# A change to a kernel

A Trainium2 kernel in Tile. Each change is traced through the code before it is run; then its result is given, and at the end why.

## The inputs

From the reference program:

~~~python
D_MODEL = 1024
BATCH = 1
SEQ = 1024
DEPTH = 2
DEC_BATCH = 1
DEC_SEQ = 32
PAST_LEN = 256
CHUNK = 64
N_MIXERS = 2
N_SGU_LAYERS = (DEPTH + 1) // 2
N_POOL_LAYERS = DEPTH // 2
D_SGU = 2 * D_MODEL
SGU_GROUPS = 8
SGU_GROUP_DIM = D_SGU // SGU_GROUPS
SGU_LEN = 128
POOL_WINDOWS = (2, 4, 8, 16)
POOL_GROUPS = len(POOL_WINDOWS)
POOL_GROUP_DIM = D_MODEL // POOL_GROUPS
POOL_MAX_W = max(POOL_WINDOWS)
POOL_STATE = POOL_MAX_W - 1
D_FF = 4 * D_MODEL
N_MOD = 6
EPS = 1e-6
kernel_name = "hybrid_sgu_pool_stream_encoder_step"
_drawn_inputs = setup_inputs
def setup_inputs(seed: int = 0) -> dict:
    key = jax.random.key(seed)
    ks = jax.random.split(key, 20)
    f32 = jnp.float32
    nrm = lambda k, shape, s=1.0: (jax.random.normal(k, shape, f32) * s)
    return {
        "x_prompt": nrm(ks[0], (BATCH, SEQ, D_MODEL)),
        "x_sample": nrm(ks[1], (DEC_BATCH, DEC_SEQ, D_MODEL)),
        "cache_pool": nrm(ks[2], (N_POOL_LAYERS, DEC_BATCH, POOL_STATE, D_MODEL)),
        "c_prompt": nrm(ks[3], (BATCH, D_MODEL)),
        "c_sample": nrm(ks[4], (DEC_BATCH, D_MODEL)),
        "g_norm": 1.0 + nrm(ks[5], (DEPTH, 4, D_MODEL), 0.05),
        "w_ada": nrm(ks[6], (DEPTH, D_MODEL, N_MOD * D_MODEL), 0.5 * D_MODEL ** -0.5),
        "b_ada": nrm(ks[7], (DEPTH, N_MOD * D_MODEL), 0.02),
        "sgu_w_in": nrm(ks[8], (N_SGU_LAYERS, D_MODEL, 2 * D_SGU), D_MODEL ** -0.5),
        "sgu_g_v": 1.0 + nrm(ks[9], (N_SGU_LAYERS, D_SGU), 0.05),
        "sgu_w_s": nrm(ks[10], (N_SGU_LAYERS, SGU_GROUPS, SGU_LEN, SGU_LEN), SGU_LEN ** -0.5),
        "sgu_b_s": 1.0 + nrm(ks[11], (N_SGU_LAYERS, SGU_GROUPS, SGU_LEN), 0.1),
        "sgu_w_out": nrm(ks[12], (N_SGU_LAYERS, D_SGU, D_MODEL), D_SGU ** -0.5),
        "pool_w_grp": nrm(ks[13], (N_POOL_LAYERS, POOL_GROUPS, POOL_GROUP_DIM, POOL_GROUP_DIM), POOL_GROUP_DIM ** -0.5),
        "pool_scale": 1.0 + nrm(ks[14], (N_POOL_LAYERS, D_MODEL), 0.1),
        "ffn_w_up": nrm(ks[15], (DEPTH, D_MODEL, D_FF), D_MODEL ** -0.5),
        "ffn_w_down": nrm(ks[16], (DEPTH, D_FF, D_MODEL), D_FF ** -0.5),
    }
def setup_inputs(seed=0):
    import zlib
    import numpy as np
    out = dict(_drawn_inputs(seed))
    spreads = {}
    factors = {}
    for name, (base, spread) in spreads.items():
        noise = np.random.default_rng([zlib.crc32(name.encode()), seed]).standard_normal(out[name].shape)
        drawn = base * np.exp(spread * noise) if base else spread * noise
        out[name] = __import__('jax').numpy.asarray(drawn.astype(out[name].dtype))
    for name, factor in factors.items():
        out[name] = (out[name] * factor).astype(out[name].dtype)
    return out
~~~

## The kernel

This version passes the check below. Parts that the changes do not touch are left out, as marked.

~~~python
from collections import deque
from contextlib import ExitStack
import concourse.bass as bass
import concourse.tile as tile
from concourse import mybir
from concourse.masks import make_identity
from concourse._compat import with_exitstack
F32 = mybir.dt.float32
F32R = mybir.dt.float32r
AF = mybir.ActivationFunctionType
ALU = mybir.AluOpType
AX = mybir.AxisListType
P = 128
D = 1024
KB = D // P
SEQ = 1024
DEC = 32
SGU = 2048
FF = 4096
EPS = 1e-6
HALO = 16
NV = 2
TILES = [(0, 384, 0), (384, 384, 0), (768, 256, DEC)]
NT = len(TILES)
W_SLOTS = 16
RAW_SLOTS = 3
WINDOWS = (2, 4, 8, 16)
@with_exitstack
def tile_stream_encoder_step(
    ctx: ExitStack,
    tc: tile.TileContext,
    x_prompt,
# ... lines 33 to 40 left out
    sgu_g_v,
    sgu_w_s,
    sgu_b_s,
    sgu_w_out,
    pool_w_grp,
    pool_scale,
    ffn_w_up,
    ffn_w_down,
    y_prompt,
    y_sample,
    state_pool_prompt,
    state_sgu_sample,
    state_pool_sample,
):
    nc = tc.nc
    act = nc.scalar.activation
    mm = nc.tensor.matmul
    time = {"pe": 0.0, "dve": 0.0}
    def tick(us):
        time["pe"] += us
        time["dve"] = max(time["dve"], time["pe"] - 4.0)
    def on_dve(op, fixed, rate):
        def run(out, *args, **kw):
            n = 1
            for k in out.shape[1:]:
                n *= k
            time["dve"] += fixed + n / rate
            return op(out, *args, **kw)
        return run
    tt = on_dve(nc.vector.tensor_tensor, 0.16, 930.0)
    stt = on_dve(nc.vector.scalar_tensor_tensor, 0.16, 840.0)
    ts = on_dve(nc.vector.tensor_scalar, 0.1, 930.0)
    def pool(name, **kw):
        return ctx.enter_context(tc.tile_pool(name=name, bufs=1, reuse_waits="tile", **kw))
    const = pool("const")
    work = pool("work")
    small = pool("small")
    psum = pool("psum", space=bass.MemoryType.PSUM)
    dram = pool("dram", space=bass.MemoryType.DRAM)
    ncol = [p + s for _, p, s in TILES]
    segs = [
        [(0, p, 0)] + ([(p, s, 1)] if s else []) for _, p, s in TILES
    ]
# ... lines 84 to 95 left out
    vecs = [
        (const if i == 1 else small).tile([P, sum(k for _, k in parts)], F32, name=f"vec{i}")
        for i, parts in enumerate(rows)
    ]
    acc = [const.tile([P, KB, HALO + n], F32, name=f"acc{t}") for t, n in enumerate(ncol)]
    xd = [dram.tile([P, KB, n], F32, name=f"xd{t}") for t, n in enumerate(ncol)]
    vd = dram.tile([SEQ + DEC, SGU], F32, name="vd")
    LAST = [(0, 0, P), (P, 0, P), (ncol[-1] - P, P - DEC, DEC)]
    xsd = dram.tile([DEC, KB, P // DEC, ncol[-1]], F32, name="xsd")
    ident = const.tile([P, P], F32, name="ident")
    make_identity(nc, ident)
    onesr = const.tile([P, P], F32R, name="ones")
    one = work.tile([P, 384], F32, tag="c", bufs=3, name="one")
# ... lines 109 to 111 left out
    squares = small.tile([P, DEC], F32, name="squares")
# ... lines 113 to 119 left out
    inv = small.tile([P, 16], F32, name="inv")
    epsT = small.tile([P, 1], F32, name="eps")
# ... lines 122 to 124 left out
    def A(t, kb, c0=0, w=None):
        w = ncol[t] - c0 if w is None else w
        return acc[t][:, kb, HALO + c0 : HALO + c0 + w]
    def room(part, t, name, dtype=F32):
        return work.tile([P, KB, ncol[t]], dtype, tag=f"h{part}{t}", bufs=1, name=name)
    def ps_up(name):
        return psum.tile([P, 512], F32, tag="pu", bufs=2, name=name)
    def ps_dn(name):
        return psum.tile([P, 512], F32, tag="pd", bufs=3, name=name)
    def ps_ms(name):
        return psum.tile([P, 512], F32, tag="pm", bufs=3, name=name)
    def t_m(name):
        return work.tile([P, 384], F32, tag="m", bufs=3, name=name)
    def t_c(name):
        return work.tile([P, 384], F32, tag="c", bufs=3, name=name)
    def t_st(name):
        return small.tile([P, 4], F32, tag="st", bufs=6, name=name)
    def t_x(name, shape):
        return small.tile(shape, F32, tag="x3", bufs=3, name=name)
    def t_raw(name):
        return work.tile([P, 1024], F32, tag="raw", bufs=RAW_SLOTS, name=name)
    vec_rows = [t_m(f"row{i}") for i in range(3)]
    def load_vectors(queue, i, part):
        at = sum(k for _, k in rows[i][: part.start])
        for ap, k in rows[i][part]:
            queue.dma_start(vec_rows[i][at : at + k, :P], ap)
            at += k
    csil = small.tile([P, KB, NV], F32, name="csil")
    csil32 = work.tile([P, NV, 256], F32, tag="aa", bufs=2, name="csil32").rearrange(
        "p v (k m) -> p (v k) m", m=32
    )[:, 0:KB, :]
    def turn_conditions():
        raw = vec_rows[2]
        nc.vector.memset(csil32, 0.0)
        act(out=raw[0:16, P : 2 * P], in_=raw[0:16, :P], func=AF.Silu)
        act(out=raw[0:16, 2 * P : 2 * P + 1], in_=epsT[0:16, :], func=AF.Abs_reciprocal_sqrt)
        pt = ps_ms("csilT")
        nc.tensor.transpose(pt[:, 0:16], raw[0:16, P : 2 * P], ident[0:16, 0:16])
        nc.vector.tensor_copy(csil, pt[:, 0:16].rearrange("p (v k) -> p k v", v=NV))
        nc.vector.tensor_copy(csil32[:, :, 0:NV], csil)
    def turn_vector(i):
        raw, v = vec_rows[i], vecs[i]
        n = v.shape[1]
        pt = ps_ms("rowT")
        nc.tensor.transpose(pt[:, :n], raw[:n, :P], ident[:n, :n])
        nc.vector.tensor_copy(v, pt[:, :n])
    gT = vecs[0]
# ... lines 172 to 174 left out
    def g_of(l, f):
        return gT[:, (l * 4 + f) * 8 : (l * 4 + f) * 8 + 8]
    ssx = small.tile([P, 9], F32, name="ssx")
    nc.vector.memset(ssx, 1.0)
    shift = small.tile([P, 2, 2, KB, NV], F32, name="shift")
    coef = small.tile([P, 2, 4, NV, KB], F32, name="coef")
    stream = []
    witem = {}
    def add_w(key, ap, shape):
        stream.append(("w", key, ap, shape))
    def add_ada(l, j):
        sl, q = j // 2, j % 2
        ada_last[(l, sl)] = len(stream)
        stream.append(
            (
                "ada",
                (l, sl, q),
                w_ada[l][q * 512 : (q + 1) * 512, sl * 256 : (sl + 1) * 256].rearrange(
# ... lines 193 to 211 left out
    def add_x(b):
        if b < 8:
            ap = x_prompt[0, b * P : (b + 1) * P, :]
        else:
            ap = x_sample[0]
        stream.append(("x", b, ap, None))
    def v_item(p, q):
        return (
            ("v", p, q),
            sgu_w_in[0][q * 256 : (q + 1) * 256, SGU + p * 512 : SGU + (p + 1) * 512].rearrange(
                "(k p) f -> p k f", p=P
            ),
            (2, 512),
        )
    def w_vpiece(p):
        for q in range(4):
            add_w(*v_item(p, q))
# ... lines 229 to 273 left out
    def some_ada(n):
        for _ in range(min(n, len(rest))):
            add, l, j = rest.pop(0)
            add(l, j)
# ... lines 278 to 285 left out
    for j in range(8):
        add_ada(0, j)
    first_ada = len(stream)
    for b in range(6, 9):
        add_x(b)
# ... lines 291 to 300 left out
        w_groups(n)
        if n < 2:
            some_ada(8)
    for n, (l, c, tiles) in enumerate(passes):
        w_chunk(n)
        if l == 0:
            some_ada(12 if len(tiles) > 1 else 4 if c in (4, 5) and tiles == every[:1] else 0)
        elif len(tiles) > 1:
            some_ada(4)
    some_ada(99)
    worder = [s[1] for s in stream if s[0] == "w"]
    wpos = {k: i for i, k in enumerate(worder)}
    wdone = set()
    raws = {}
    loads = {}
    state = {"issued": 0, "next": 0, "raw": 0, "used": 0, "folds": 0, "early": 0}
    deferred = []
    def in_raw(k):
        kind, key = stream[k][:2]
        return kind != "x" and not (kind == "ada" and k < first_ada)
    junk = room("l", NT - 1, "xsq")
    x_room = {}
    x_rows = {}
    def x_place(b):
        if b == 0:
            x_room["x"] = room("h", 1, "x_rows0")
        elif b in (3, 6):
            x_room["x"] = room("h", NT - 1, f"x_rows{b}")
        if b == 5:
            r = work.tile([P, 1024], F32, tag="W", bufs=W_SLOTS, name="x_rows5")
            return r.rearrange("p (k n) -> p k n", n=P)
        if b == 8:
            return junk[:, :, P : 2 * P]
        at = b % 3 * D
        flat = x_room["x"].rearrange("p k n -> p (k n)")
        return flat[:, at : at + D].rearrange("p (k n) -> p k n", n=P)
    def issue():
        while state["issued"] < len(stream):
            k = state["issued"]
            kind, key, ap, shape = stream[k]
            if k < first_ada and (kind == "ada" or key == 5):
                if state["early"] == W_SLOTS // 2:
                    return
                state["early"] += 1
            if in_raw(k):
                if state["raw"] == RAW_SLOTS:
                    return
                state["raw"] += 1
                r = t_raw(f"raw{k}")
            elif kind == "x":
                r = x_place(key)
            else:
                r = work.tile([P, 1024], F32, tag="W", bufs=W_SLOTS, name=f"raw{k}")
            if kind == "x":
                nr = P if key < 8 else DEC
                i = nc.sync.dma_start(
                    r[:nr], ap.rearrange("t (k n) -> t k n", n=P)
                )
            else:
                i = nc.sync.dma_start(r.rearrange("p (a b) -> p a b", a=shape[0]), ap)
            raws[k] = r
            loads[key] = i.ins
            state["issued"] += 1
    def do_w(key, r):
        wh = work.tile([P, 1024], F32R, tag="W", bufs=W_SLOTS, name="wh_" + "_".join(map(str, key)))
        wl = work.tile([P, 1024], F32R, tag="W", bufs=W_SLOTS, name="wl_" + "_".join(map(str, key)))
        act(out=wh, in_=r, func=AF.Copy)
        witem[key] = (wh, wl)
        if key[:2] == ("v", 0):
            def low():
                tt(out=wl, in0=r, in1=wh.bitcast(F32), op=ALU.subtract)
                state["raw"] -= 1
                issue()
            late_lo.append(low)
# ... lines 375 to 396 left out
    def gather(name, parts):
        pa = ps_ms(name)
        for a, x in enumerate(parts):
            n = x.shape[1] * x.shape[2]
# ... lines 401 to 411 left out
    def do_ada_pe(l, sl, q, r):
        if q == 0:
            ada_acc[0] = ps_ms(f"ada{l}_{sl}")
        pa = ada_acc[0]
        for c in range(4):
# ... lines 417 to 428 left out
        nc.vector.transpose(out=s[:, :256], in_=pa[:, :256])
        def fold():
            x = s[:, :256].rearrange("p (h a j) -> p a h j", h=2, a=4)
            pb = gather(f"adat{l}_{sl}", [x[:, a, :, 0:NV] for a in range(4)])
            ada_finish(
                l, sl // 4, 2 * (sl % 4), pb[:, : 2 * NV].rearrange("p (k v) -> p k v", v=NV)
            )
        pe_folds.append(fold)
    def do_ada(l, sl, q, r, w):
        nq = w // 128
        if q == 0:
            aas = [
                work.tile([P, 512], F32, tag="aa", bufs=2, name=f"aa{l}_{sl}_{w}_{i}")
# ... lines 442 to 444 left out
            ada_acc["tiles"] = aas
# ... lines 446 to 459 left out
        if i == 0:
            ada_acc["sums"] = small.tile([P, NV, DEC], F32, tag="sums", bufs=2, name=f"sums{l}_{which}")
        sums = ada_acc["sums"]
        for j, x in enumerate(ada_acc["tiles"]):
            time["dve"] += 0.1 + 512 / 930.0
            nc.vector.transpose(out=r[:, j * 512 : (j + 1) * 512], in_=x)
        nb = w // DEC
        time["dve"] += 0.1 + 2 * w / 930.0
        nc.vector.tensor_reduce(
            out=sums[:, :, i * nb : (i + 1) * nb],
# ... lines 470 to 473 left out
        if i < ns - 1:
            return
        state["folds"] += 1
        def fold():
            state["folds"] -= 1
            x = sums.rearrange("p v (k a) -> p a v k", a=4)
            pa = gather(f"ada{l}_{which}", [x[:, a] for a in range(4)])
            ada_finish(l, which, 0, pa[:, : NV * KB].rearrange("p (v k) -> p k v", v=NV))
        defer(fold, fold_lag[0])
    fold_lag = [3.0]
    def defer(step, us=None):
        at = 0.0 if us is None else max(time["pe"], time["dve"]) + us
        deferred.append((at, step))
    def run_deferred(force=False):
        n = len(deferred)
        while n > 0 and (force or deferred[0][0] <= time["pe"]):
            deferred.pop(0)[1]()
            n -= 1
    def x_squares(b):
        r = x_rows[b]
        nr = P if b < 8 else DEC
        act(
            out=junk[:nr, :, :P],
            in_=r[:nr],
            func=AF.Square,
            accum_out=ssx[:nr, b : b + 1],
        )
    def x_turn(b):
        r = x_rows[b]
        t = min(b // 3, 2)
        c0 = (b - 3 * t) * P
        nr = P if b < 8 else DEC
        for half in range(2):
            pt = ps_ms(f"xT{b}_{half}")
            for i in range(4):
                k = half * 4 + i
                nc.tensor.transpose(
                    pt[:, i * nr : (i + 1) * nr], r[:nr, k, :], ident[:nr, :nr]
                )
            dst = acc[t][:, half * 4 : half * 4 + 4, HALO + c0 : HALO + c0 + nr]
            src = pt[:, : 4 * nr].rearrange("p (a b) -> p a b", a=4)
            if half == 0 or b == 0:
                nc.vector.tensor_copy(dst, src)
            else:
                act(out=dst, in_=src, func=AF.Copy)
    def do_x(b, r):
        x_rows[b] = r
    def stream_ready():
        k = state["next"]
        if k >= len(stream):
            return False
        if stream[k][0] == "w":
            i = wpos[stream[k][1]] - W_SLOTS // 2
            return i < 0 or worder[i] in wdone
        return True
    def stream_step():
        k = state["next"]
        kind, key, ap, shape = stream[k]
        issue()
        run_deferred(force=folds_hold(kind, key))
        r = raws.pop(k)
        if kind == "w":
            do_w(key, r)
        elif kind == "wide":
            do_ada(*key, r, 512)
        elif kind == "ada":
            if k < first_ada:
                do_ada_pe(*key, r)
            else:
                do_ada(*key, r, 256)
        else:
            do_x(key, r)
        state["next"] += 1
        if k < first_ada and (kind == "ada" or key == 5):
            state["early"] -= 1
        if in_raw(k) and not (kind == "w" and key[:2] == ("v", 0)):
            state["raw"] -= 1
        issue()
    def folds_hold(kind, key):
        if kind not in ("ada", "wide"):
            return False
        ns = 4 if kind == "ada" else 2
        return key[2] == 0 and key[1] % ns == 0 and state["folds"] > 1
    def stream_waits():
        kind, key = stream[state["next"]][:2]
        if kind == "w":
            return bool(fillers) and wpos[key] > state["used"] + 5 and time["dve"] > time["pe"] + 1.0
        if folds_hold(kind, key):
            return True
        return kind in ("ada", "wide") and time["dve"] > time["pe"] + 0.5
    def need_w(key):
        state["used"] = max(state["used"], wpos[key])
        while key not in witem:
            assert stream_ready(), key
            stream_step()
        return witem[key]
    def need_ada(l, which):
        k = max(ada_last[(l, which * 4 + i)] for i in range(4))
        while state["next"] <= k:
            assert stream_ready()
            stream_step()
        run_deferred(True)
        run_deferred(True)
    def w_finish(key):
        wdone.add(key)
# ... lines 579 to 581 left out
    def pull(force=False):
        def open_(f):
            return force or gates.get(f[0], 0.0) <= time["pe"]
        if sticky:
            f = sticky[-1]
            if not open_(f):
                return False
            sticky.pop()
        else:
            f = next((f for f in list(fillers)[:2] if open_(f)), None)
            if f is None:
                return False
        try:
            step = next(f[1])
        except StopIteration:
            fillers.remove(f)
            return True
        if step is True:
            sticky.append(f)
        elif step is not False:
            gates[f[0]] = max(time["pe"], time["dve"]) + step
        return True
    def weave(streams=1):
        if streams:
            n = 0
            run_deferred()
            while n < streams and stream_ready() and not stream_waits():
                stream_step()
                n += 1
        while time["dve"] < time["pe"] and fillers:
            if not pull():
                break
    def finish(tag):
        while any(f[0] == tag for f in fillers):
            pull(True)
    def diagonals(t, r0, blk, dg, tag):
        pb = ps_ms(f"pb_{tag}")
        for b, (c0, w) in enumerate(blk):
            act(out=dg[:w, c0 : c0 + w], in_=ident[:w, :w], func=AF.Copy, scale=r0[:w, b : b + 1])
        for b, (c0, w) in enumerate(blk):
            mm(pb[:, c0 : c0 + w], ones[:w, :], dg[:w, c0 : c0 + w], start=True, stop=True)
        return pb
    def roots(r0, ms, q, ss):
        ts(ms, ss, 1.0 / D, EPS, op0=ALU.mult, op1=ALU.add)
        act(out=r0, in_=ms, func=AF.Abs_reciprocal_sqrt)
        tt(out=q, in0=r0, in1=r0, op=ALU.mult)
        stt(out=q, in0=q, scalar=-0.5, in1=ms, op0=ALU.mult, op1=ALU.mult)
        stt(out=r0, in0=q, scalar=1.5, in1=r0, op0=ALU.add, op1=ALU.mult)
    def spread(t, ss, tag, out, dg):
        npr, nsm = TILES[t][1], TILES[t][2]
        blk = [(c * P, P) for c in range(npr // P)] + ([(npr, nsm)] if nsm else [])
        nb = len(blk)
        ms, r0, q = t_st(f"ms_{tag}"), t_st(f"r0_{tag}"), t_st(f"q_{tag}")
        roots(r0[:, :nb], ms[:, :nb], q[:, :nb], ss[:, :nb])
        yield False
        out.append(diagonals(t, r0, blk, dg, tag))
        yield False
    class Stat:
        def __init__(self, t, tag, split=True):
            self.t, self.tag, self.n, self.split = t, tag, ncol[t], split
        def square(self, k, src=None):
# ... lines 643 to 651 left out
            if w == 1:
                for j in [k - 1] if k < 7 else [6, 7] if self.split else [6]:
                    if j == 1 and not self.split:
                        stt(
                            out=sq[:, 0, :],
# ... lines 657 to 670 left out
            if k + w == KB and self.split:
                self.parts = [
                    work.tile([P, 384], F32R, tag=g, bufs=3, name=f"s{g}_{self.tag}") for g in "cm"
# ... lines 674 to 684 left out
        def finish(self, out):
            n = self.n
            yield 1.2
            pn = ps_ms(f"pn_{self.tag}")
            for i, x in enumerate(self.parts):
                mm(pn[:, :n], onesr, x[:, :n], start=i == 0, stop=i == 1)
            tick(0.4)
            q = t_m(f"q_{self.tag}")[:, :n]
            r = work.tile([P, 384], F32, tag="rr", bufs=2, name=f"r_{self.tag}")[:, :n]
# ... lines 694 to 700 left out
    def residual(st, l, cf, tag, out, store=True, stat=True):
# ... lines 702 to 704 left out
        def load(k2):
            xos[k2] = t_x(f"xo_{tag}_{k2}", [P, 2, n])
            nc.sync.dma_start(xos[k2], xd[t][:, 2 * k2 : 2 * k2 + 2, :])
        got = []
        yield from st.finish(got)
# ... lines 710 to 732 left out
        if store:
            nc.sync.dma_start(xd[t], acc[t][:, :, HALO:])
        out.append(st2)
    def modulate(st, l, cf, sh, keep=False):
        t = st.t
        got = []
        yield from st.finish(got)
        yield from apply(t, l, cf, sh, got[0])
    def apply(t, l, cf, sh, r, keep=False):
        if not (keep and t < NT - 1):
            hh[t] = room("h", t, f"hh{l}_{cf}_{t}", F32R)
            hl[t] = room("l", t, f"hl{l}_{cf}_{t}", F32R)
# ... lines 745 to 774 left out
    def first_norm(t):
        n = ncol[t]
        nb = 3
        cp = t_c(f"r_h0_{t}")
        got = []
        yield from spread(t, ssx[:, 3 * t : 3 * t + nb], f"h0_{t}", got, cp)
        act(out=cp[:, :n], in_=got[0][:, :n], func=AF.Copy)
        yield "statistics"
        yield from apply(t, 0, 0, 0, cp, keep=True)
    def scaled(t, ks, c0, w):
        if hh[t] is None:
            hh[t] = room("h", t, f"hx_{t}", F32R)
            hl[t] = room("l", t, f"lx_{t}", F32R)
        for k in ks:
            act(
                out=hh[t][:, k, c0 : c0 + w],
                in_=A(t, k, c0, w),
                func=AF.Copy,
                scale=coef[:, 0, 0, 0, k : k + 1],
            )
        for k in ks:
            stt(
                out=hl[t][:, k, c0 : c0 + w],
                in0=A(t, k, c0, w),
                scalar=coef[:, 0, 0, 0, k : k + 1],
                in1=hh[t][:, k, c0 : c0 + w].bitcast(F32),
                op0=ALU.mult,
                op1=ALU.subtract,
            )
    def full(t):
        cp = t_c(f"r_h0_{t}")
        pb = diagonals(t, rv[:, 3 * t : 3 * t + 3], [(c * P, P) for c in range(3)], cp, f"h0_{t}")
        act(out=cp[:, : ncol[t]], in_=pb[:, : ncol[t]], func=AF.Copy)
        yield False
        yield from apply(t, 0, 0, 0, cp, keep=True)
    def products(ps, n, terms):
        last = len(terms) - 1
        tick(3 * len(terms) * (0.004 + n / 2265.0))
        for i, (wh, wl, rh, rl) in enumerate(terms):
            mm(ps[:, :n], wh, rh, start=i == 0, stop=False)
            mm(ps[:, :n], wh, rl, start=False, stop=False)
            mm(ps[:, :n], wl, rh, start=False, stop=i == last)
    rv = small.tile([P, 9], F32, name="rv")
    rms = small.tile([P, 9, 2], F32, name="rms")
    bias = []
    early_vt = {}
    ssqv = small.tile([P, 9, 4], F32, name="ssqv")
    nc.vector.memset(ssqv, 1.0)
    def v_mm(ps, p, b, ks):
        if b < 8:
            t, c0, m = min(b // 3, 2), (b - 3 * min(b // 3, 2)) * P, P
        else:
            t, c0, m = 2, 256, DEC
        for k in ks:
            wh, wl = need_w(("v", p, k // 2))
            o = (k % 2) * 512
            if b == 8:
                a = hs[k // 4][:, k % 4, :]
                tick(0.46)
                mm(ps[: 2 * m, :], a, wh[:, o : o + 512], start=k == 0, stop=False)
                mm(ps[: 2 * m, :], a, wl[:, o : o + 512], start=False, stop=k == KB - 1)
                if k % 2 == 1:
                    w_finish(("v", p, k // 2))
                continue
            tick(0.69)
            a_h = hh[t][:, k, c0 : c0 + m]
            a_l = hl[t][:, k, c0 : c0 + m]
            mm(ps[:m, :], a_h, wh[:, o : o + 512], start=k == 0, stop=False)
            mm(ps[:m, :], a_h, wl[:, o : o + 512], start=False, stop=False)
            mm(ps[:m, :], a_l, wh[:, o : o + 512], start=False, stop=k == KB - 1)
    def v_end(ps, p, b):
        m = P if b < 8 else DEC
        vt = early_vt.pop(b) if p == 0 and b in early_vt else t_x(f"vt{p}_{b}", [P, 512])
        z = ps
        if p == 0 and b < 3:
            tt(out=vt, in0=vt, in1=bias[0], op=ALU.add)
            z = vt
            ps = bias[1]
        elif p == 0 and b < 6:
            stt(out=vt, in0=ps, scalar=rv[:, b : b + 1], in1=bias[0], op0=ALU.mult, op1=ALU.add)
            z = vt
        elif b == 8:
            act(out=vt[:m, :], in_=ps[m : 2 * m, :], func=AF.Copy)
            tt(out=vt[:m, :], in0=vt[:m, :], in1=ps[:m, :], op=ALU.add)
            z = vt
        act(out=vt[:m, :], in_=z[:m, :], func=AF.Gelu_apprx_tanh)
        act(out=ps[:m, :], in_=vt[:m, :], func=AF.Square, accum_out=ssqv[:m, b, p : p + 1])
        nc.sync.dma_start(vd[b * P : b * P + m, p * 512 : (p + 1) * 512], vt[:m, :])
    def statistics(h):
        while next(h) != "statistics":
            pass
    def stream_to(kind, key):
        k = max(i for i, s in enumerate(stream) if s[0] == kind and s[1] == key)
        while state["next"] <= k:
            stream_step()
        run_deferred()
    early_ps = [(ps_dn if b < 3 else ps_up)(f"pv0_{b}") for b in range(5)]
    h2 = first_norm(NT - 1)
    def early_mm(bs, ks, second):
        for b in bs:
            t, c0 = b // 3, b % 3 * P
            for k in ks:
                wh, wl = witem[("v", 0, k // 2)]
                tick(0.23 if second else 0.46)
                a_h, a_l = hh[t][:, k, c0 : c0 + P], hl[t][:, k, c0 : c0 + P]
                w = slice(k % 2 * 512, k % 2 * 512 + 512)
                for a in (a_h,) if second else (a_h, a_l):
                    mm(
                        early_ps[b],
                        a,
                        (wl if second else wh)[:, w],
                        start=k == 0 and a is a_h and not second,
                        stop=k == KB - 1 and second,
                    )
    def early_end(bs):
        for b in bs:
            v_end(early_ps[b], 0, b)
    def slice_(sl):
        stream_to("ada", (0, sl, 1))
    def fold():
        pe_folds.pop(0)()
    def weights(p, q):
        stream_to("w", ("v", p, q))
    def shift_products():
        x = shift[:, 0, 0, :, 0]
        parts_of_shift = small.tile([P, KB, 2], F32R, name="parts_of_shift")
        act(out=parts_of_shift[:, :, 0], in_=x, func=AF.Copy)
        tt(
            out=parts_of_shift[:, :, 1],
            in0=x,
            in1=parts_of_shift[:, :, 0].bitcast(F32),
            op=ALU.subtract,
        )
        prow = ps_dn("prow")
        for k in range(KB):
            for w in witem[("v", 0, k // 2)]:
                mm(
                    prow[0:2, :],
                    parts_of_shift[:, k, :],
                    w[:, k % 2 * 512 : k % 2 * 512 + 512],
                    start=k == 0 and w is witem[("v", 0, 0)][0],
                    stop=k == KB - 1 and w is witem[("v", 0, 3)][1],
                )
        row = work.tile([P, 512], F32, tag="aa", bufs=2, name="shift_row")
        act(out=row[0:2, :], in_=prow[0:2, :], func=AF.Copy)
        return row, prow
    def spread_shift(got):
        row, prow = got
        pbias = ps_dn("pbias")
        mm(pbias, ones[0:2, :], row[0:2, :], start=True, stop=True)
        bias.append(work.tile([P, 512], F32, tag="aa", bufs=2, name="shift_rows"))
        act(out=bias[0], in_=pbias, func=AF.Copy)
        bias.append(prow)
    def early_read(b):
        vt = early_vt[b] = t_x(f"vt0_{b}", [P, 512])
        act(out=vt, in_=early_ps[b], func=AF.Copy, scale=rv[:, b : b + 1])
    def roots_of(t):
        c = slice(3 * t, 3 * t + 3)
        roots(rv[:, c], rms[:, c, 0], rms[:, c, 1], ssx[:, c])
    front, rear = (0, 1, 2), (3, 4, 5)
    fresh = onesr.unsqueeze(1).broadcast_to([P, 4, P])
    def warm(n):
        for _ in range(n):
            mm(early_ps[4].rearrange("p (a b) -> p a b", a=4), onesr, fresh, start=True, stop=True)
    with tc.manual_schedule():
# ... lines 940 to 945 left out
        turn_conditions()
        stream_to("x", 0)
        x_turn(0)
        turn_vector(0)
        turn_vector(1)
        slice_(4)
        warm(3)
        x_squares(0)
        fold()
        warm(3)
        weights(0, 0)
        scaled(0, (0, 1), 0, P)
        early_mm((0,), (0, 1), False)
        late_lo.pop()()
        early_mm((0,), (0, 1), True)
        stream_to("x", 2)
        x_turn(1)
        x_turn(2)
        scaled(0, (0, 1), P, 2 * P)
        slice_(5)
        early_mm((1, 2), (0, 1), False)
        fold()
        early_mm((1, 2), (0, 1), True)
        load_vectors(nc.gpsimd, 2, slice(2, 4))
        weights(0, 1)
        scaled(0, (2, 3), 0, 3 * P)
        early_mm(front, (2, 3), False)
        late_lo.pop()()
        slice_(6)
        early_mm(front, (2, 3), True)
        fold()
        weights(0, 2)
        scaled(0, (4, 5), 0, 3 * P)
        early_mm(front, (4, 5), False)
        late_lo.pop()()
        x_squares(1)
        x_squares(2)
        early_mm(front, (4, 5), True)
        stream_to("x", 5)
        x_turn(3)
        x_turn(4)
        slice_(7)
        x_turn(5)
        fold()
        weights(0, 3)
        scaled(0, (6, 7), 0, 3 * P)
        x_squares(3)
        early_mm(front, (6, 7), False)
        late_lo.pop()()
        scaled(1, (0, 1), 0, 3 * P)
        x_squares(4)
        x_squares(5)
        early_mm(front, (6, 7), True)
        roots_of(0)
        slice_(0)
        early_ps.append(ps_ms("pv0_5"))
        early_mm(rear, (0, 1), False)
        fold()
        f0 = full(0)
        next(f0)
        for b in front:
            early_read(b)
        early_mm(rear, (0, 1), True)
        scaled(1, (2, 3), 0, 3 * P)
        slice_(1)
        early_mm(rear, (2, 3), False)
        fold()
        next(f0)
        early_mm(rear, (2, 3), True)
        scaled(1, (4, 5), 0, 3 * P)
        slice_(2)
        early_mm(rear, (4, 5), False)
        fold()
        next(f0)
        early_mm(rear, (4, 5), True)
        scaled(1, (6, 7), 0, 3 * P)
        stream_to("x", 8)
        weights(1, 0)
        slice_(3)
        early_mm(rear, (6, 7), False)
        fold()
        next(f0)
        row = shift_products()
        weights(1, 1)
        early_mm(rear, (6, 7), True)
        next(f0)
        spread_shift(row)
        weights(1, 2)
        roots_of(1)
        turn_vector(2)
        x_turn(6)
        weights(1, 3)
        ps = ps_dn("pv1_0")
        v_mm(ps, 1, 0, range(KB))
        for b in front:
            early_end((b,))
        x_turn(7)
        x_turn(8)
        f1 = full(1)
        next(f1)
        early_end((3,))
        v_end(ps, 1, 0)
        ps = ps_dn("pv1_1")
        v_mm(ps, 1, 1, range(KB))
        next(f1)
        early_end((4,))
        next(f1)
        early_end((5,))
        v_end(ps, 1, 1)
        for b in (6, 7, 8):
            x_squares(b)
        ps = ps_dn("pv1_2")
        v_mm(ps, 1, 2, range(KB))
        next(f1)
        next(f1)
        next(h2)
        v_end(ps, 1, 2)
        statistics(h2)
        for _ in h2:
            pass
    hs = []
    for half in range(2):
        x = work.tile([P, 384], F32R, tag="rr", bufs=2, name=f"hs{half}")[:, : 8 * DEC].rearrange(
            "p (k n) -> p k n", k=4
        )
        ks = slice(4 * half, 4 * half + 4)
        nc.vector.tensor_copy(x[:, :, 0:DEC], hh[NT - 1][:, ks, 256 : 256 + DEC])
        nc.vector.tensor_copy(x[:, :, DEC:], hl[NT - 1][:, ks, 256 : 256 + DEC])
        hs.append(x)
    def v_rms(t):
        c = slice(3 * t, 3 * t + 3)
        x, m, q = rv[:, c], rms[:, c, 0], rms[:, c, 1]
        nc.vector.tensor_reduce(out=x, in_=ssqv[:, c, :], op=ALU.add, axis=AX.X)
        ts(m, x, 1.0 / SGU, EPS, op0=ALU.mult, op1=ALU.add)
        act(out=x, in_=m, func=AF.Sqrt)
        nc.vector.reciprocal(out=x, in_=x)
        tt(out=q, in0=x, in1=x, op=ALU.mult)
        stt(out=q, in0=q, scalar=-0.5, in1=m, op0=ALU.mult, op1=ALU.mult)
        stt(out=x, in0=q, scalar=1.5, in1=x, op0=ALU.add, op1=ALU.mult)
    v_order = [(1, b) for b in range(3, 6)] + [(p, b) for p in range(2) for b in range(6, 9)]
    v_order += [(p, b) for p in range(2, 4) for b in range(9)]
    time["dve"] = time["pe"] + 8.0
    for p, b in v_order:
        ps = ps_dn(f"pv{p}_{b}")
        v_mm(ps, p, b, range(KB))
        v_end(ps, p, b)
        if p == 2 and b < NT:
            with tc.issue_after(loads[("v", 2, 3)]):
                nc.sync.dma_start(xd[b], acc[b][:, :, HALO:])
        if p == 3 and b % 3 == 2:
            v_rms(b // 3)
        weave()
    def sgu_state():
        for q in range(4):
            vs = t_x(f"vst{q}", [P, 512])
            nc.sync.dma_start(vs[:DEC, :], vd[SEQ : SEQ + DEC, q * 512 : (q + 1) * 512])
            gb = t_x(f"gvb{q}", [P, 512])
            nc.sync.dma_start(
                gb[:DEC, :], sgu_g_v[0, q * 512 : (q + 1) * 512].partition_broadcast(DEC)
            )
            stt(
                out=vs[:DEC, :],
                in0=vs[:DEC, :],
                scalar=rv[:DEC, 8:9],
                in1=gb[:DEC, :],
                op0=ALU.mult,
                op1=ALU.mult,
            )
            nc.sync.dma_start(state_sgu_sample[0, 0, :, q * 512 : (q + 1) * 512], vs[:DEC, :])
            yield False
    fillers.append(("state", sgu_state()))
    fold_lag[0] = 0.3
    pending = []
    def flush():
        while pending:
            pending.pop(0)()
    def t_hid(kind, name):
        return work.tile([P, 384], F32R, tag="h" + kind, bufs=5, name=name)
    def split(dst_hi, dst_lo, src, n):
        act(out=dst_hi[:, :n], in_=src[:, :n], func=AF.Copy)
        tt(out=dst_lo[:, :n], in0=src[:, :n], in1=dst_hi[:, :n].bitcast(F32), op=ALU.subtract)
    def accumulate(t, d, ps, first):
        n = ncol[t]
        if first:
            act(out=A(t, d), in_=ps[:, :n], func=AF.Copy)
        else:
            tt(out=A(t, d), in0=A(t, d), in1=ps[:, :n], op=ALU.add)
    def up_terms(wkey, t):
        wh, wl = need_w(wkey)
        return [
            (wh[:, k * P : (k + 1) * P], wl[:, k * P : (k + 1) * P], hh[t][:, k, :], hl[t][:, k, :])
            for k in range(KB)
        ]
    sgu_stack = ExitStack()
    sgu = sgu_stack.enter_context(tc.tile_pool(name="sgu", bufs=1, reuse_waits="tile"))
    def sgu_group(g):
        wt = sgu.tile([P, P], F32, tag="wt", bufs=2, name=f"wt{g}")
        bb = sgu.tile([P, P], F32, tag="bs", bufs=2, name=f"bs{g}")
        with tc.issue_after(loads[("v", 2, 3)]):
            nc.sync.dma_start(wt, sgu_w_s[0, g])
            nc.scalar.dma_start(bb, sgu_b_s[0, g].partition_broadcast(P))
        def turn():
            pt = ps_ms(f"wsT{g}")
            nc.tensor.transpose(pt[:, :P], wt, ident)
            nc.vector.tensor_copy(wt, pt[:, :P])
            nc.vector.memset(wt[64:P, 0:64], 0.0)
        return wt, bb, [turn]
    def sgu_item(p, t, mix, after):
        gs, tiles = mixes[p]
        last = t == tiles[-1]
        n = ncol[t]
        col0, npr, nsm = TILES[t]
        nch = npr // P
        hid = []
        vls, wrs = {}, {}
        def inputs(g):
            vl = vls[g] = t_x(f"vl{g}_{t}", [P, 3, 256])
            nc.sync.dma_start(
                vl[:, :nch, :],
                vd[col0 : col0 + npr, g * 256 : (g + 1) * 256].rearrange("(c p) d -> p c d", p=P),
            )
            if nsm:
                nc.gpsimd.memset(vl[:, nch, :], 0.0)
                nc.sync.dma_start(
                    vl[:nsm, nch, :], vd[SEQ : SEQ + nsm, g * 256 : (g + 1) * 256]
                )
        def factors(g):
            wt, _, turn = mix[g]
            while turn:
                turn.pop()()
            wr = wrs[g] = t_m(f"wr{g}_{t}")
            for c in range(nch):
                b = col0 // P + c
                ts(wr[:, c * P : (c + 1) * P], wt, rv[:, b : b + 1], None, op0=ALU.mult)
            if nsm:
                nc.vector.memset(wr[:, npr : npr + nsm], 0.0)
                ts(wr[:nsm, npr : npr + nsm], wt[:nsm, :nsm], rv[:nsm, 8:9], None, op0=ALU.mult)
        us = []
        def up(g, k):
            if k == 0:
                inputs(g)
            ps = ps_up(f"pu{g}_{t}_{k}")
            products(ps, n, up_terms(("u", p, g, k), t))
            if k == 0:
                factors(g)
            if last:
                w_finish(("u", p, g, k))
            u = t_m(f"u{g}_{t}_{k}")
            act(out=u[:, :n], in_=ps[:, :n], func=AF.Gelu_apprx_tanh)
            us.append(u)
        def gate(g):
            vl, wr, bb = vls[g], wrs[g], mix[g][1]
            sps = []
            tick(0.48 * nch + 0.2)
            for k in range(2):
                sp = ps_dn(f"psp{g}_{t}_{k}")
                sps.append(sp)
                for c in range(nch):
# ... lines 1204 to 1218 left out
            for k, sp in enumerate(sps):
                f = 2 * g + k
                s = t_c(f"s{g}_{t}_{k}")
                stt(
                    out=s[:, :npr].rearrange("p (c j) -> p c j", j=P),
                    in0=sp[:, :npr].rearrange("p (c j) -> p c j", j=P),
                    scalar=gvT[:, f : f + 1],
                    in1=bb.unsqueeze(1).broadcast_to([P, nch, P]),
                    op0=ALU.mult,
                    op1=ALU.add,
                )
                if nsm:
                    stt(
                        out=s[:, npr : npr + nsm],
                        in0=sp[:, npr : npr + nsm],
                        scalar=gvT[:, f : f + 1],
                        in1=bb[:, :nsm],
                        op0=ALU.mult,
                        op1=ALU.add,
# ... lines 1238 to 1242 left out
        def down():
            for d in range(KB):
                ps = ps_dn(f"po{gs[0]}_{t}_{d}")
                terms = []
                for j, (a, b) in enumerate(hid):
# ... lines 1248 to 1251 left out
                accumulate(t, d, ps, gs[0] == 0)
                if d == 0 and after is not None:
                    st = Stat(t, f"rs_{t}")
                if after is not None:
                    st.square(d)
                if last and d % 4 == 3:
                    for g in gs:
                        w_finish(("o", p, g, d // 4))
                weave(d % 2)
            if after is not None:
                after(st)
        for j in range(4):
# ... lines 1264 to 1270 left out
    def ffn_item(p, t, after):
        l, c, tiles = passes[p]
        last = t == tiles[-1]
        n = ncol[t]
        hid = []
        def up(j):
            ps = ps_up(f"pf{l}_{c}_{t}_{j}")
            products(ps, n, up_terms(("up", p, j), t))
            if last:
                w_finish(("up", p, j))
            r = t_m(f"r{l}_{c}_{t}_{j}")
            act(out=r[:, :n], in_=ps[:, :n], func=AF.Relu)
            a, b = t_hid("h", f"fh{l}_{c}_{t}_{j}"), t_hid("l", f"fl{l}_{c}_{t}_{j}")
            act(out=r[:, :n], in_=r[:, :n], func=AF.Square)
            split(a, b, r, n)
            hid.append((a, b))
        def down():
            for d in range(KB):
                ps = ps_dn(f"pg{l}_{c}_{t}_{d}")
                wh, wl = need_w(("dn", p, d // 2))
                terms = []
# ... lines 1292 to 1296 left out
                accumulate(t, d, ps, c == 0)
                if d == 0 and after is not None:
                    st = Stat(t, f"rf{l}_{t}", l == 0 or t < NT - 1)
                if after is not None:
                    st.square(d)
                    if l == 1 and t == NT - 1:
                        scale_last(d)
                        if d in (2, 4, 6):
                            turn_last(d - 2)
                            turn_last(d - 1)
                if last and d % 2 == 1:
                    w_finish(("dn", p, d // 2))
                weave(d % 2)
            if after is not None:
                after(st)
        for j in range(4):
# ... lines 1313 to 1318 left out
    def scale_last(d):
        t = NT - 1
        if d == 0:
            last_ps["x"], last_ps["raw"] = (
                room(part, 0, f"xlast_{part}").rearrange("p k n -> p (k n)").rearrange(
                    "p (b d) -> p b d", d=D
# ... lines 1325 to 1328 left out
            for i, (c0, r0, nr) in enumerate(LAST):
                for r1 in range(r0, r0 + nr, DEC):
                    nc.sync.dma_start(
                        last_ps["raw"][r1 : r1 + DEC, i, :].rearrange("p (m n) -> p m n", n=DEC),
                        src[:, :, c0 + r1 : c0 + r1 + DEC],
                    )
        if d in (3, 4, 5):
            i, r0, nr = d - 3, LAST[d - 3][1], LAST[d - 3][2]
            nc.vector.transpose(
                out=last_ps["x"][r0 : r0 + nr, i, :], in_=last_ps["raw"][r0 : r0 + nr, i, :]
            )
        for c0, w, v in segs[t]:
            a = A(t, d, c0, w)
            act(out=a, in_=a, func=AF.Copy, scale=coef[:, 1, 3, v, d : d + 1])
    def turn_last(d):
        half = d // 4
        for i, (c0, _, _) in enumerate(LAST):
            if d % 4 == 0:
                take = ps_up if half == 0 and i < 2 else (ps_ms if half == 0 or i < 2 else ps_dn)
                last_ps[(i, half)] = take(f"yT{i}_{half}")
            nc.tensor.transpose(
                last_ps[(i, half)][:, (d % 4) * P : (d % 4 + 1) * P], A(NT - 1, d, c0, P), ident
            )
    def mix_to_ffn(st, l):
        t = st.t
        out = []
        need_ada(l, 2)
        yield from residual(st, l, 1, f"r1_{l}_{t}", out)
        if l == 1 and t == NT - 1:
            for q in range(P // DEC):
                nc.sync.dma_start(xsd[:, :, q, :], acc[t][DEC * q : DEC * (q + 1), :, HALO:])
        need_ada(l, 4)
        yield from modulate(out[0], l, 2, 3)
    def to_ffn0(st):
        fillers.append((f"ffn0_{st.t}", mix_to_ffn(st, 0)))
    for p, (gs, tiles) in enumerate(mixes):
# ... lines 1365 to 1370 left out
    def to_pool(st):
# ... lines 1372 to 1374 left out
        def run():
# ... lines 1376 to 1490 left out
            for g in range(4):
# ... lines 1492 to 1495 left out
                else:
                    wg = late.tile([P, 2, 256], F32, tag="wg", bufs=1, name=f"wg{t}_{g}")
# ... lines 1498 to 1510 left out
    def run_ffn(l, after):
        for p, (pl, c, tiles) in enumerate(passes):
            if pl != l:
                continue
            for t in tiles:
                if c == 0:
                    if any(f[0] == f"ffn{l}_{t}" for f in fillers):
                        flush()
                    finish(f"ffn{l}_{t}")
                ffn_item(p, t, after if c == 7 else None)
    run_ffn(0, to_pool)
    def to_out(st):
# ... lines 1523 to 1527 left out
        if nsm:
            blocks.append((npr, nsm, y_sample[0]))
        def last():
            turn_last(KB - 2)
            pn = ps_dn("pn_last")
# ... lines 1533 to 1591 left out
_INS = [
# ... lines 1593 to 1596 left out
_OUTS = [
# ... lines 1598 to 1603 left out
def kernel(**inputs):
# ... lines 1605 to 1612 left out
    arrays, args = {}, []
    for name in _INS:
        a = _np.ascontiguousarray(inputs[name])
        arrays[f"in_{name}_dram"] = a
        args.append(
            nc.dram_tensor(
# ... lines 1619 to 1621 left out
    for i, (shape, dtype) in enumerate(_OUTS):
        dt = _mybir.dt.from_np(_np.dtype(dtype))
        args.append(nc.dram_tensor(f"out_{i}_dram", shape, dt, kind="ExternalOutput").ap())
# ... lines 1625 to 1629 left out
~~~

## The check

Each version is built for the chip and then run in the instruction-level simulator with its race detector on. The run must end, and the outputs must be finite and agree with the reference within bounds. A version can fail by a data race, a semaphore race, a deadlock, NaN or inf, wrong values, a read of memory that it has not written, or a refusal by the build. The simulator fills memory that was never written with NaN and refuses most reads of bytes that still belong to an earlier tile. Tile gives a tile its slot at its first write; tiles of one tag take their slots in the order in which the code first writes them, while other ready work may be reordered; a deadlock over slots is found when the kernel is built.

## Change 1, to the kernel above

~~~diff
--- before.py
+++ after.py
@@ -53,7 +53,9 @@
     state_pool_sample,
 ):
     nc = tc.nc
-    act = nc.scalar.activation
+    last = {}
+    def act(**kw):
+        last["act"] = nc.scalar.activation(**kw).ins
     mm = nc.tensor.matmul
     time = {"pe": 0.0, "dve": 0.0}
     def tick(us):
@@ -65,7 +67,7 @@
             for k in out.shape[1:]:
                 n *= k
             time["dve"] += fixed + n / rate
-            return op(out, *args, **kw)
+            last["dve"] = op(out, *args, **kw).ins
         return run
     tt = on_dve(nc.vector.tensor_tensor, 0.16, 930.0)
     stt = on_dve(nc.vector.scalar_tensor_tensor, 0.16, 840.0)
@@ -313,7 +315,7 @@
     wdone = set()
     raws = {}
     loads = {}
-    state = {"issued": 0, "next": 0, "raw": 0, "used": 0, "folds": 0, "early": 0}
+    state = {"issued": 0, "next": 0, "raw": 0, "used": 0, "folds": 0, "early": 0, "squared": False}
     deferred = []
     def in_raw(k):
         kind, key = stream[k][:2]
@@ -326,10 +328,7 @@
             x_room["x"] = room("h", 1, "x_rows0")
         elif b in (3, 6):
             x_room["x"] = room("h", NT - 1, f"x_rows{b}")
-        if b == 5:
-            r = work.tile([P, 1024], F32, tag="W", bufs=W_SLOTS, name="x_rows5")
-            return r.rearrange("p (k n) -> p k n", n=P)
-        if b == 8:
+        if b in (5, 8):
             return junk[:, :, P : 2 * P]
         at = b % 3 * D
         flat = x_room["x"].rearrange("p k n -> p (k n)")
@@ -338,7 +337,9 @@
         while state["issued"] < len(stream):
             k = state["issued"]
             kind, key, ap, shape = stream[k]
-            if k < first_ada and (kind == "ada" or key == 5):
+            if kind == "x" and key > 5 and not state["squared"]:
+                return
+            if k < first_ada and kind == "ada":
                 if state["early"] == W_SLOTS // 2:
                     return
                 state["early"] += 1
@@ -544,7 +545,7 @@
         else:
             do_x(key, r)
         state["next"] += 1
-        if k < first_ada and (kind == "ada" or key == 5):
+        if k < first_ada and kind == "ada":
             state["early"] -= 1
         if in_raw(k) and not (kind == "w" and key[:2] == ("v", 0)):
             state["raw"] -= 1
@@ -905,7 +906,7 @@
             in1=parts_of_shift[:, :, 0].bitcast(F32),
             op=ALU.subtract,
         )
-        prow = ps_dn("prow")
+        prow = ps_ms("prow")
         for k in range(KB):
             for w in witem[("v", 0, k // 2)]:
                 mm(
@@ -920,7 +921,7 @@
         return row, prow
     def spread_shift(got):
         row, prow = got
-        pbias = ps_dn("pbias")
+        pbias = ps_ms("pbias")
         mm(pbias, ones[0:2, :], row[0:2, :], start=True, stop=True)
         bias.append(work.tile([P, 512], F32, tag="aa", bufs=2, name="shift_rows"))
         act(out=bias[0], in_=pbias, func=AF.Copy)
@@ -969,6 +970,7 @@
         load_vectors(nc.gpsimd, 2, slice(2, 4))
         weights(0, 1)
         scaled(0, (2, 3), 0, 3 * P)
+        x_squares(1)
         early_mm(front, (2, 3), False)
         late_lo.pop()()
         slice_(6)
@@ -976,91 +978,92 @@
         fold()
         weights(0, 2)
         scaled(0, (4, 5), 0, 3 * P)
+        x_squares(2)
         early_mm(front, (4, 5), False)
         late_lo.pop()()
-        x_squares(1)
-        x_squares(2)
+        weights(0, 3)
+        slice_(7)
         early_mm(front, (4, 5), True)
         stream_to("x", 5)
         x_turn(3)
+        fold()
         x_turn(4)
-        slice_(7)
+        scaled(0, (6, 7), 0, 3 * P)
         x_turn(5)
-        fold()
-        weights(0, 3)
-        scaled(0, (6, 7), 0, 3 * P)
-        x_squares(3)
         early_mm(front, (6, 7), False)
         late_lo.pop()()
         scaled(1, (0, 1), 0, 3 * P)
-        x_squares(4)
-        x_squares(5)
+        slice_(0)
         early_mm(front, (6, 7), True)
+        for b in rear:
+            x_squares(b)
+        state["squared"] = True
         roots_of(0)
-        slice_(0)
+        fold()
+        slice_(1)
         early_ps.append(ps_ms("pv0_5"))
         early_mm(rear, (0, 1), False)
-        fold()
         f0 = full(0)
         next(f0)
         for b in front:
             early_read(b)
+        fold()
         early_mm(rear, (0, 1), True)
         scaled(1, (2, 3), 0, 3 * P)
-        slice_(1)
+        slice_(2)
         early_mm(rear, (2, 3), False)
         fold()
         next(f0)
         early_mm(rear, (2, 3), True)
         scaled(1, (4, 5), 0, 3 * P)
-        slice_(2)
+        slice_(3)
+        stream_to("x", 8)
+        weights(1, 0)
         early_mm(rear, (4, 5), False)
         fold()
         next(f0)
         early_mm(rear, (4, 5), True)
         scaled(1, (6, 7), 0, 3 * P)
-        stream_to("x", 8)
-        weights(1, 0)
-        slice_(3)
+        weights(1, 1)
         early_mm(rear, (6, 7), False)
-        fold()
         next(f0)
-        row = shift_products()
-        weights(1, 1)
+        weights(1, 2)
         early_mm(rear, (6, 7), True)
         next(f0)
+        roots_of(1)
+        weights(1, 3)
+        f1 = full(1)
+        next(f1)
+        ps = [ps_dn(f"pv1_{b}") for b in range(3)]
+        v_mm(ps[0], 1, 0, range(KB))
+        next(f1)
+        next(f1)
+        row = shift_products()
         spread_shift(row)
-        weights(1, 2)
-        roots_of(1)
-        turn_vector(2)
+        early_end((0,))
+        v_end(ps[0], 1, 0)
+        v_mm(ps[1], 1, 1, range(KB))
+        next(f1)
+        next(f1)
+        early_end((1,))
+        early_end((2,))
+        v_end(ps[1], 1, 1)
         x_turn(6)
-        weights(1, 3)
-        ps = ps_dn("pv1_0")
-        v_mm(ps, 1, 0, range(KB))
-        for b in front:
-            early_end((b,))
+        v_mm(ps[2], 1, 2, range(KB))
+        for b in (6, 7, 8):
+            x_squares(b)
         x_turn(7)
         x_turn(8)
-        f1 = full(1)
-        next(f1)
         early_end((3,))
-        v_end(ps, 1, 0)
-        ps = ps_dn("pv1_1")
-        v_mm(ps, 1, 1, range(KB))
-        next(f1)
+        v_end(ps[2], 1, 2)
+        turn_vector(2)
         early_end((4,))
-        next(f1)
         early_end((5,))
-        v_end(ps, 1, 1)
-        for b in (6, 7, 8):
-            x_squares(b)
-        ps = ps_dn("pv1_2")
-        v_mm(ps, 1, 2, range(KB))
-        next(f1)
-        next(f1)
+        ps = ps_dn("pv1_3")
+        v_mm(ps, 1, 3, range(KB))
         next(h2)
-        v_end(ps, 1, 2)
         statistics(h2)
+        v_end(ps, 1, 3)
         for _ in h2:
             pass
     hs = []
@@ -1082,7 +1085,10 @@
         tt(out=q, in0=x, in1=x, op=ALU.mult)
         stt(out=q, in0=q, scalar=-0.5, in1=m, op0=ALU.mult, op1=ALU.mult)
         stt(out=x, in0=q, scalar=1.5, in1=x, op0=ALU.add, op1=ALU.mult)
-    v_order = [(1, b) for b in range(3, 6)] + [(p, b) for p in range(2) for b in range(6, 9)]
+    behind = ExitStack()
+    for e in ("act", "dve"):
+        behind.enter_context(tc.issue_after(last[e]))
+    v_order = [(1, b) for b in range(4, 6)] + [(p, b) for p in range(2) for b in range(6, 9)]
     v_order += [(p, b) for p in range(2, 4) for b in range(9)]
     time["dve"] = time["pe"] + 8.0
     for p, b in v_order:
@@ -1095,6 +1101,7 @@
         if p == 3 and b % 3 == 2:
             v_rms(b // 3)
         weave()
+    behind.close()
     def sgu_state():
         for q in range(4):
             vs = t_x(f"vst{q}", [P, 512])
@@ -1143,7 +1150,7 @@
         bb = sgu.tile([P, P], F32, tag="bs", bufs=2, name=f"bs{g}")
         with tc.issue_after(loads[("v", 2, 3)]):
             nc.sync.dma_start(wt, sgu_w_s[0, g])
-            nc.scalar.dma_start(bb, sgu_b_s[0, g].partition_broadcast(P))
+            nc.sync.dma_start(bb, sgu_b_s[0, g].partition_broadcast(P))
         def turn():
             pt = ps_ms(f"wsT{g}")
             nc.tensor.transpose(pt[:, :P], wt, ident)
~~~

### Trace

1. Hunks in order.
- `act` becomes a keyword-only wrapper that records `.ins` in `last["act"]`. `run` records `last["dve"]`. Both now return None.
- `state` gains `"squared"`.
- x block 5 moves from a `W` tile to `junk[:, :, P:2P]`, which block 8 also uses.
- `issue()` holds x6..x8 until `squared`. `early` counts only ada items.
- `prow` and `pbias` move from tag `pd` to `pm`.
- The manual schedule is reordered: squares, slices, folds, `full(1)`, shift products, three `pv1_*` tiles and `pv1_3`.
- `v_order` starts at (1,4). The v loop runs under two `issue_after` contexts.
- The `bb` load moves from the scalar queue to sync.

2. Wrapper. Every printed call is keyword form, `act(out=..., in_=...)`, and no printed caller uses a return value. Is `last` shadowed? `products`, `sgu_item`, `ffn_item` and `to_out` bind their own local `last`, while `act` and `run` close over the dictionary. Hidden calls cannot be examined. Nothing printed breaks.

3. x placement. `flat` has 8*288 = 2304 columns, so b=3 takes 0..1023 and b=4 takes 1024..2047. b=5 would need 2048..3071, which does not fit; `junk` columns 128..255 of 288 hold it. `x_squares` writes `junk[:nr, :, :P]`, columns 0..127, which are disjoint from it.

Can x8 overwrite x5? x8 is issued only after `state["squared"] = True`, which follows `x_turn(5)` and `x_squares(5)`. Both readers are therefore already recorded on the same tile, and the DMA gets its WAR wait.

4. `x_rows6` in tag `h` + `h2`, one buffer. Its predecessor `x_rows3` is read by `x_turn(3)`, `x_turn(4)`, `x_squares(3)` and `x_squares(4)`, all emitted before the flag. Can the gate leave a block missing at `raws.pop(k)`? Before the flag the last stream call is `slice_(0)`, and the ada items for slices 0..3 precede x6 by `for j in range(8): add_ada(0, j)`. After the flag, `stream_step` calls `issue()` before `raws.pop(k)`. x6 is present when popped.

5. `x_rows0` and `hh[1]` share `room("h", 1)`. Its readers are `x_turn(0..2)` and `x_squares(0..2)`. The latter two squares moved earlier, and all precede `scaled(1, (0, 1), ...)`. `x_squares(1)` follows `stream_to("x", 2)`, so its rows exist.

6. `W` slots, 16. Early ada tiles are capped at 8, and v piece 0 makes 4*2 = 8 tiles, for a total of 16. v piece 1 adds 8 only after slices 0..3 have been consumed, since they precede it in the stream: 8+8 = 16. With x5 gone, the uncounted x5 takes no slot. The count fits exactly.

7. Stream order and `late_lo`. The section placing slices 4..7, x0..x5 and v piece 0 is left out. `weights(0, 3)` now precedes `slice_(7)` and `stream_to("x", 5)`; `stream_to` steps everything up to the named item and is a no-op if already past, so either order works. Is a low half popped wrongly? The (0,2) entry is popped just before `weights(0, 3)`, and `early_mm(front, (4, 5), True)` follows. The (0,3) entry is popped after `early_mm(front, (6, 7), False)` and before its True pass. Raw slots are returned in time.

8. Folds. Slice 7 is folded after `x_turn(3)` and before `scaled(0, (6, 7), ...)`, which reads `coef` for k=6,7. Slices 0, 1, 2 and 3 are each followed by one `fold()`, so `pe_folds` empties before `shift_products` reads `shift`. No fold runs on an empty list.

9. `pm` has 3 banks. `pv0_5` holds one from the first rear products until `early_end((5,))`. During slices 1..3 the others are one accumulator, one gather and one diagonal tile, each evacuated before the next need exceeds two.

Once `prow` is taken, it lives until `early_end((2,))` through `bias[1]`. Only `pbias` is then allocated, and it is read by `act(out=bias[0], in_=pbias, ...)`. The `diagonals` of `full(1)` comes in the first `next(f1)`, before `prow`. `x_turn(6)` comes after `early_end((2,))`. Three suffice, provided hidden `apply` takes no lasting `pm` tile; `f0` drove it under the old order with `pv0_5` held.

10. `pd` has 3 banks. `pv1_0..2` replace early tiles 0..2, whose last reads are `early_read(b)`; `v_end` for b<3 uses `vt` and `bias[1]` instead. `pv1_3` needs `pv1_0`, released by `v_end(ps[0], 1, 0)`, emitted earlier. This closes.

11. `x3` has three slots. `vt0_0..2` fill them. `early_end((0,))` ends the first with its DMA before `vt1_0` is written, and 1 and 2 end before `vt1_1`. Each later tile has a predecessor already finished in code order.

12. `aa` has two slots: `csil32` and `shift_row`, then `shift_rows`. `csil32` has no printed use after slice 3. v piece 1 is appended by `w_vpiece` as one run, so `weights(1, 3)` should not leave a half-done wide ada; the lines that place it are left out.

13. Generators. `f0` gets five `next` calls, as before, and so does `f1` (1, then 2, then 2). `v_mm(..., 1, 3, ...)` reads `hh[1]` after the fifth. Does rewriting `hh[1]` disturb rear products? All `early_mm(rear, ...)` calls precede `f1`. `h2` starts after `x_turn(6..8)` and `x_squares(6..8)`, so room `h`/`l` of tile 2 is free of pending readers. `turn_vector(2)` keeps its `m` slot longer, past `f1`; `f0` formerly ran with that slot held too.

14. `roots_of(1)` follows `x_squares` of 3..5, and `early_end((3,))` follows both it and `spread_shift`. `bias[0]` and `bias[1]` exist before `early_end((0,))`. The v pairs (1,0..3) in the block plus (1,4),(1,5) and the rest cover every `vd` block and every `ssqv` column once.

15. `issue_after`: edges run from later instructions to an already emitted one on the same engine, so these edges by themselves form no cycle. `behind.close()` ends them. The `bb` load on sync is a plain DMA, which the Trainium skill's DMA page permits from SP, and it joins `wt` under the existing block. Its consumers keep a tracked dependency.

16. Weighing: no fault followed. The riskiest access is x8's DMA into the bytes of x5, closed by `if kind == "x" and key > 5 and not state["squared"]`. Next is `prow` among three `pm` banks, closed by `early_end((2,))` preceding `x_turn(6)`. Residual risk lies in left-out `apply` and stream lines. The forecast is a pass.

Verdict before the run: it passes the check (chance of passing: 80 in 100).

### Result

The version passed the check. It also gave the right result on a Trainium2 chip.

## Why change 1 passed

A near version deadlocked:

~~~text
DeadlockException: Deadlock detected!
Tile raw36_1136 (needed by I-1137, InstDMACopy from kernel.py::361) is waiting for a slot of tag 'raw' of pool 'work' (bufs=3); all of that tag's slots are held by raw33_674, raw34_700, raw35_725.
Tile vt1_0_805 (needed by I-806, InstActivation from kernel.py::58) is waiting for a slot of tag 'x3' of pool 'small' (bufs=3); all of that tag's slots are held by vt0_0_548, vt0_1_550, vt0_2_552.
Tile xT6_1_871 (needed by I-872, InstMatmult from kernel.py::511) is waiting for a slot of tag 'pm' of pool 'psum' (bufs=3); all of that tag's slots are held by prow_782, pv0_5_526, xT6_0_865.
[cut]
~~~

From that version to this one:

~~~diff
--- before.py
+++ after.py
@@ -1041,10 +1041,11 @@
         row = shift_products()
         spread_shift(row)
+        early_end((0,))
         v_end(ps[0], 1, 0)
         v_mm(ps[1], 1, 1, range(KB))
         next(f1)
         next(f1)
-        for b in front:
-            early_end((b,))
+        early_end((1,))
+        early_end((2,))
         v_end(ps[1], 1, 1)
         x_turn(6)
~~~

The deciding place is tag `x3`: `t_x` gives it `bufs=3`. `early_read(b)` first writes `vt0_0`, `vt0_1` and `vt0_2`, filling all three slots. Each slot frees only when `early_end` has run that block's Gelu, its square and the store `nc.sync.dma_start(vd[...], vt[:m, :])`.

`v_end(ps[0], 1, 0)` first writes a fourth tile, `vt1_0`, in its Gelu activation. In this version `early_end((0,))` stands before it, so `vt0_0` has its last use first. `early_end((1,))` and `early_end((2,))` then free slots before `vt1_1` and `vt0_3`.

The near version put all three `early_end` calls after `v_end(ps[0], 1, 0)`. The message names that pair: `vt1_0_805`, needed by an InstActivation, waits while `vt0_0_548`, `vt0_1_550` and `vt0_2_552` hold the slots. The Gelu, square and store that would release them stand later in the code, inside `tc.manual_schedule()`.

The `pm` line very likely follows from this: `prow_782` is also released by those stuck `early_end` calls, as `bias[1]`, so `xT6_1_871` waits. The `raw` line is likely downstream too; the message is cut.

The rule, from the code's slot counts and the message: inside the manual schedule, a tile's slot must not be one that only work written later on the same engine than the first write that needs it can release. The near version gave no program for a chip.

The trace in hindsight. Step 11 decided it, with the true reason: three `x3` slots, filled by `vt0_0..2`, and "`early_end((0,))` ends the first with its DMA before `vt1_0` is written". The recounts agree: five `next` calls each for `f0` and `f1`, 16 `W` slots, three `pd` banks, 2304 columns in `flat`.

Step 16 ranked x8's DMA and `prow` above the slot the near version lost; `early_end((2,))` precedes `x_turn(6)` in both versions, so it is not what differs.

Steps 7, 9, 12 and 13 leaned on left-out lines, including `apply`, `do_ada_pe` and the placing of the stream. The simulator pass settles that their slot counts build and give right values there; the chip result was also right. No second fault was named.

To carry over. When a manual schedule moves the work that ends a tile, list the tag's slot holders at each new first write, and check that one holder's last use, read or write, is written before it.
